# A change to a kernel

A Trainium2 kernel in raw Bass. Each change is traced through the code before it is run; then its result is given, and at the end why.

## The inputs

From the reference program:

~~~python
D_MODEL = 1024
BATCH = 1
SEQ = 1024
DEPTH = 1
N_MIXERS = 2
N_SB_LAYERS = (DEPTH + N_MIXERS - 1) // N_MIXERS
N_NSA_LAYERS = DEPTH // N_MIXERS
N_HEADS = 16
HEAD_DIM = 64
MIX_WIDTH = N_HEADS * HEAD_DIM
N_KV_HEADS = 4
GROUP = N_HEADS // N_KV_HEADS
SB_IN = 3 * MIX_WIDTH
NSA_IN = MIX_WIDTH + 6 * N_KV_HEADS * HEAD_DIM + 3 * N_HEADS
D_FF = ((8 * D_MODEL + 2) // 3 + 255) // 256 * 256
PLE_DIM = 256
Q_BLOCK = 128
REL_BUCKETS = 32
REL_MAX_DIST = 128
CMP_LEN = 32
CMP_STRIDE = 16
CMP_HIDDEN = 256
SEL_LEN = 64
SEL_TOPK = 16
WINDOW = 512
FORCED_SCORE = 100.0
EPS = 1e-6
_first_inputs = first_inputs
_narrow_inputs = first_inputs
EXPAND = 2
D_INNER = EXPAND * D_MODEL
D_CONV = D_INNER // 2
D_RET = D_INNER - D_CONV
RET_HEADS = 4
RET_QK_DIM = 256
RET_V_DIM = D_RET // RET_HEADS
CONV_WIDTH = 31
CHUNK = 128
ROPE_BASE = 10000.0
NORM_EPS = 1e-6
N_IN = 3 * D_CONV + 2 * RET_HEADS * RET_QK_DIM + 2 * D_RET
_first_inputs_2 = second_inputs
CHUNK_3 = 64
def setup_inputs(seed=0):
    out = dict(first_inputs(seed))
    for name, value in second_inputs(seed + 1).items():
        if name != "x":
            out[name + "_2"] = value
    for name, value in third_inputs(seed + 2).items():
        if name != "x":
            out[name + "_3"] = value
    return out
def setup_inputs(seed=0):
    import zlib
    import numpy as np
    out = dict(_drawn_inputs(seed))
    spreads = {}
    factors = {'conv_b_3': 2.71, 'ple_norm_w_3': 4.004}
    for name, (base, spread) in spreads.items():
        noise = np.random.default_rng([zlib.crc32(name.encode()), seed]).standard_normal(out[name].shape)
        drawn = base * np.exp(spread * noise) if base else spread * noise
        out[name] = __import__('jax').numpy.asarray(drawn.astype(out[name].dtype))
    for name, factor in factors.items():
        out[name] = (out[name] * factor).astype(out[name].dtype)
    return out
~~~

## The kernel

This version passes the check below. Parts that the changes do not touch are left out, as marked.

~~~python
from contextlib import ExitStack
import numpy as np
import concourse.bass as bass
from concourse import mybir
P = 128
D = 1024
KT = D // P
T = 1024
HALF = T // 2
F32 = mybir.dt.float32
F32R = mybir.dt.float32r
ACT = mybir.ActivationFunctionType
# ... lines 13 to 22 left out
CHUNKS = T // P
# ... lines 24 to 26 left out
S5_TAU, S5_H, S5_N = 8, 16, 64
# ... lines 28 to 32 left out
SSD_HEADS, SSD_P, SSD_GROUPS, SSD_N = 16, 64, 4, 128
SSD_TAPS = 4
# ... lines 35 to 156 left out
MATS = ["ident", "after", "upto", "ones", "span_end"]
# ... lines 158 to 193 left out
def units(name, i=None):
    return Count(i, UNITS[name], UNIT0[name])
def panels(name, i=None):
    return Count(i, PANELS[name], PANEL0[name])
def build(nc, ins, out, last=None):
# ... lines 199 to 203 left out
    with ctx:
        sems = {}
        def S(name):
            if name not in sems:
                sems[name] = ctx.enter_context(nc.semaphore(name))
            return sems[name]
        def sb(name, shape, dt=F32, stack=ctx):
            return stack.enter_context(nc.sbuf_tensor(name, shape, dt))
        def dram(name, shape):
            return nc.dram_tensor(name, shape, F32, kind="Internal").ap()
        banks = [ctx.enter_context(nc.psum_tensor(f"bank{b}", [P, 512], F32)) for b in range(2)]
# ... lines 215 to 225 left out
        da = sb("da", [P, CHUNKS, SSD_HEADS])
        msum = sb("msum", [P, 2 * P])
        with ExitStack() as st:
            rv = sb("rv", [P, 6, CHUNKS], F32, st)
            gs = sb("gs", [P, 2, 2, KT], F32, st)
            with ExitStack() as st1:
                r_col = sb("r_col", [P, 2, CHUNKS], F32, st1)
            gg = sb("gg", [P, KT], F32, st)
            vm = sb("vm", [P, CHUNKS], F32, st)
            r_row = sb("r_row", [P, T], F32, st)
        dtmp = sb("dtmp", [P, CHUNKS, SSD_HEADS])
        expA = sb("expA", [P, SSD_HEADS])
        modg = sb("modg", [P, KT])
        s5c = sb("s5c", [P, 12, S5_PAIRS])
        s5p = sb("s5p", [P, 2, S5_TAU + 1, S5_PAIRS])
# ... lines 241 to 247 left out
        M = {name: mats[:, i, :] for i, name in enumerate(MATS)}
        span_mask = mats[:, MATS.index("upto"):, :].rearrange("p n t -> p (n t)")
# ... lines 250 to 258 left out
        with ExitStack() as st:
# ... lines 260 to 262 left out
            vtok = sb("vtok", [P, 2, CHUNKS, 2 * P], F32, st)
# ... lines 264 to 295 left out
        with ExitStack() as st:
# ... lines 297 to 299 left out
            vt = sb("vt", [P, CHUNKS, 2 * P], F32, st)
# ... lines 301 to 314 left out
        with ExitStack() as st:
            spill = sb("spill", [P, 2, T], F32, st)
            xc = sb("xc", [P, 2, T + 16], F32, st)
            s5t = sb("s5t", [P, 2, 4, S5_TAU, S5_H], F32, st)
            pb = sb("pb", [P, 2, 4, S5_TAU, S5_H], F32, st)
            w1 = sb("w1", [P, 2, 2, 4, P], F32, st)
            dt_rows = w1[0:SSD_HEADS, 0, :, :, :].rearrange("p c q n -> p (c q n)")
            w3 = sb("w3", [P, 2, 8, S5_TAU, S5_H], F32, st)
# ... lines 323 to 328 left out
            dec = sb("dec", [P, 3, CHUNKS, SSD_HEADS], F32, st)
        s5 = h[:, :, :].rearrange("p k t -> p (k t)").rearrange("p (c q b) -> p c q b", c=2, q=S5_PAIRS)
        with ExitStack() as st:
            f = sb("f", [P, 2, 16, P], F32, st)
            zf = sb("zf", [P, 2, KT, P], F32, st)
            xt = sb("xt", [P, D], F32, st)
# ... lines 335 to 341 stand in the diff
            state = sb("state", [P, D], F32, st)
            ys = sb("ys", [P, D], F32, st)
            dd = sb("dd", [P, KT, P], F32, st)
            gz = sb("gz", [P, D], F32, st)
            sq2 = sb("sq2", [P, D], F32, st)
        with ExitStack() as st:
            y5 = sb("y5", [P, 2, T], F32, st)
            yg = sb("yg", [P, 2, T], F32, st)
            y5h = sb("y5h", [P, KT, T], F32R, st)
            y5l = sb("y5l", [P, KT, T], F32R, st)
        with ExitStack() as st:
            z5 = sb("z5", [P, 2, T], F32, st)
            sig5 = sb("sig5", [P, 2, HALF], F32, st)
            vt5 = sb("vt5", [P, 2, HALF], F32, st)
        vh, vl = xh[:, 0:4, :], xl[:, 0:4, :]
        gate_spill = dram("gate_spill", [2, KT, P, T])
# ... lines 358 to 367 stand in the diff
            return Count(None, c, b) if isinstance(i, int) else Count(i, c, b)
        def turns(eng, n):
            yield 0
# ... lines 371 to 383 left out
        def xbc_panel(e):
            return panels("xbc_first") + e if e < XBC_FIRST else panels("xbc") + (e - XBC_FIRST)
        def turn_unit(name, kind, i):
            return units(name) + TURN_UNIT[kind, i]
        def ret_unit(kind, hd):
            return units("ret") + RET_UNIT[kind, hd]
        def ret_panel(kind, hd):
            return panels("ret") + RET_PANEL[kind, hd]
        def a_unit(key):
            return units("attn") + ATTN_UNIT[key]
        def a_panel(key):
            return panels("attn") + ATTN_PANEL[key[:2]]
# ... lines 396 to 403 left out
        def _(sp):
            for s in range(2):
                sp.dma_start(raw[:, s].rearrange("p k n -> p (k n)"), wstream[s]).then_inc(S(f"panel_in{s}"), 16)
                sp.wait_ge(S(f"pair_in{2 * s + 1}"), 16)
            def stream(first, last):
                with sp.Fori(first // 2, last // 2) as i:
                    for s in range(2):
                        sp.wait_ge(S("panel_split"), i * 4 + (2 * s - 2))
                        sp.dma_start(raw[:, s].rearrange("p k n -> p (k n)"), wstream[i * 2 + s]).then_inc(
                            S(f"panel_in{s}"), 16)
            def stream_one(q):
                sp.wait_ge(S("panel_split"), split_count(q - 2, 1))
                sp.dma_start(raw[:, q % 2].rearrange("p k n -> p (k n)"), wstream[q]).then_inc(
# ... lines 417 to 428 left out
            else:
                q0 = PANEL0["s5_u"] + 4
                stream_around(2, q0)
                sp.wait_ge(S("norm_low"), SPLIT0["second_final"] + 2 * KT)
                sp.dma_start(bc[:, :, :, :, :].rearrange("p n a q h -> p n (a q h)"),
                             ins["s5_bc"].rearrange("n p a q h -> p n (a q h)")).then_inc(S("bc_in"), 16)
                u_channels = spills[0:KT].rearrange("k p x -> (k p) x").rearrange(
                    "(g h) (t b) -> h g t b", h=S5_H, t=S5_TAU)
                q1 = PANEL0["xbc_first"] + 2
                for q in range(q0, q1 + 6):
                    if q == q1:
                        for m in range(2):
                            sp.wait_ge(S(f"spilled{m}"), 4 * 16)
                    for tau in {q1: [0], q1 + 1: [1, 2], q1 + 2: [3, 4], q1 + 3: [5, 6], q1 + 4: [7]}.get(q, []):
                        sp.dma_start(u5[tau * S5_H:(tau + 1) * S5_H, :, :], u_channels[:, :, tau, :]
                                     ).then_inc(S("u5_in"), 16)
                    stream_one(q)
# ... lines 446 to 451 stand in the diff
                        sp.wait_ge(S("gz_ready"), c - 1)
                    t = slice(c * P, (c + 1) * P)
                    sp.dma_start(f[:, c % 2], spills[3 * KT:3 * KT + 16, :, t].rearrange("k p t -> p k t")
                                 ).then_inc(S(f"f_in{c % 2}"), 16)
                    for m in range(2 if c == 0 else 0):
                        sp.wait_ge(S(f"spilled{m}"), 16 * 20)
                    sp.dma_start(zf[:, c % 2], spills[2 * KT:3 * KT, :, t].rearrange("k p t -> p k t")
                                 ).then_inc(S(f"z_in{c % 2}"), 16)
                    if c == 1:
                        sp.wait_ge(S("s5_added"), KT)
                        for tau in range(S5_TAU):
                            sp.dma_start(y_spill.rearrange("(g h) t b -> h g t b", h=S5_H)[:, D // S5_H - 8:, tau, :],
                                         u5[tau * S5_H:(tau + 1) * S5_H, D // S5_H - 8:, :]).then_inc(S("y_last"), 16)
                stream(q2, n_panels)
            sp.wait_ge(S("stored"), 128)
        @block.gpsimd
        def _(pool):
            nc.gpsimd.memset(eps[:, :], EPS).then_inc(S("eps"), 1)
            def split(panel, freed, back, gains=None, halves=range(2)):
                slot = panel.b % 2
                pool.wait_ge(S(f"panel_in{slot}"), panel.half(1) * 16)
                if gains is not None:
                    pool.wait_ge(S("setup"), 32)
                    nc.gpsimd.tensor_tensor(raw[:, slot], raw[:, slot],
                                            col(gains, 0, KT).unsqueeze(2).broadcast_to([P, KT, P]), ALU.mult
# ... lines 477 to 479 left out
                for part in halves:
                    k = slice(part * SLABS, (part + 1) * SLABS)
                    if freed is not None and part == 0:
                        pool.wait_ge(S("unit_half"), freed.value(-back))
                    if freed is not None and part == 1:
                        pool.wait_ge(S("unit_done"), freed.value())
                    nc.gpsimd.tensor_copy(wh[:, slot, k], raw[:, slot, k]).then_inc(S("panel_high"), 1)
                    pool.wait_ge(S("panel_high"), split_count(panel.b, part) if panel.i is None else panel.double(part + 1))
                    nc.gpsimd.tensor_tensor(wl[:, slot, k], raw[:, slot, k], wh[:, slot, k].bitcast(F32),
                                            ALU.subtract).then_inc(S("panel_split"), 1)
            def turn(name, i, before):
# ... lines 491 to 496 left out
                for m, halves in order:
                    freed, back = before[m] if m < 2 else (units(name, i) + freed_after(name, i, m - 2),
                                                           PANEL_BACK[name][m - 2])
                    split(panels(name, i) + m, freed, back, "ssd_norm_w_3" if name == "ssd_out" else None, halves)
# ... lines 501 to 517 left out
        def _(pe):
# ... lines 519 to 537 left out
            def split_done(panel, part):
                pe.wait_ge(S("panel_split"), split_count(panel.b, part) if panel.i is None else panel.double(part + 1))
            def tile(unit, slot, slabs, rhs, between=None, split=None, panel=None):
                for th in range(2):
                    if th and between is not None:
                        between()
# ... lines 544 to 555 left out
            def tile_x(unit, panel, high=xh, low=xl, between=None, split=None):
                tile(unit, panel.b % 2, range(KT), [(high[:, k, :], low[:, k, :]) for k in range(KT)], between, split,
                     panel)
# ... lines 559 to 585 left out
                        mm = nc.tensor.transpose(banks[2 + c][:, p * P:(p + 1) * P], pb[:, c, p, :, :], M["ident"])
# ... lines 587 to 597 left out
            def s5_inputs(n):
                pe.wait_ge(S("w1_ready"), n + 1)
                pe.wait_ge(S("u5_in"), S5_TAU * 16)
# ... lines 601 to 618 left out
            def s5_outputs(n):
                pe.wait_ge(S("pc_ready"), n + 1)
                if n:
                    pe.wait_ge(S("s5_added"), n)
                else:
                    pe.wait_ge(S("s5_scanned"), 1)
                for q in range(8):
                    rows = slice(q % 2 * S5_N, (q % 2 + 1) * S5_N)
                    for c in range(2):
                        mm = nc.tensor.matmul(banks[4 + q % 2][:, q // 2 * P + 1:(q // 2 + 1) * P],
                                              pb[rows, c, q // 2, :, :], s5[rows, c, 4 * n + q // 2, 0:S5_BLOCKS - 1],
                                              start=c == 0, stop=c == 1, skip_group_check=True)
                mm.then_inc(S("s5_carried"), 1)
# ... lines 632 to 713 left out
                    mm = nc.tensor.matmul(banks[7][:, c:c + 1], r_row[:, c * P:(c + 1) * P], M["ident"][:, 0:1],
                                          start=c == 0, stop=True, skip_group_check=True)
# ... lines 716 to 861 left out
            def gate(name, split, norm):
                for p in range(KT):
                    tile_x(units(name) + 2 * p, panels(name) + p, split=split if p == 0 else None,
                           between=(lambda: norm_sum(norm, p - 2)) if p >= 2 else None)
# ... lines 866 to 885 left out
            def retention(n):
# ... lines 887 to 956 left out
                else:
                    pe.wait_ge(S("mean_acc"), KT)
                    for th in range(2):
                        nc.tensor.matmul(banks[MEAN_BANK + th][:, :], M["ones"], conv_sum[:, th * HALF:(th + 1) * HALF],
                                         start=True, stop=True).then_inc(S("mean_sum"), 1)
                for th in range(2):
                    pe.wait_ge(S("squares_added"), n * 2 + th + 1)
                    nc.tensor.matmul(banks[2 + th][:, :], M["ones"], qr[:, 0, th * HALF:(th + 1) * HALF],
# ... lines 965 to 976 left out
            def hidden_and_out(name, high, low, sem, norm, in_high=xh, in_low=xl, split=None):
                for kind, i in TURN_ORDER:
                    unit, panel = turn_unit(name, kind, i), panels(name) + TURN_PANEL[kind, i]
                    if kind == "in":
# ... lines 981 to 983 left out
                        for m in range(2):
                            tile_x(unit + 2 * m, panel + m, in_high, in_low)
# ... lines 986 to 994 left out
            if "s5_u" in run:
                plain("s5_u", "second_final", paired=True)
                for e in range(XBC_FIRST):
                    tile_x(xbc_unit(e), xbc_panel(e))
                pe.wait_ge(S("h_kept"), 4 * KT)
                for p in range(14):
                    name, m = ("s5_z", p) if p < 8 else ("ssd_z", p - 8)
                    tile_x(units(name) + 2 * m, panels(name) + m,
                           between=(lambda: s5_kernel(p)) if p < KT else None)
                    if 0 <= p - 1 < KT:
                        s5_inputs(p - 1)
                split_done(panels("dt") + 1, 1)
                for th in range(2):
                    bank_free(units("dt") + th)
                    t = slice(th * HALF, (th + 1) * HALF)
                    for k in range(KT):
                        slot = (PANEL0["dt"] + 1) % 2
                        mm = mm3(banks[th][0:SSD_HEADS, :], wh[:, slot, k, 0:SSD_HEADS], wl[:, slot, k, 0:SSD_HEADS],
# ... lines 1013 to 1016 left out
                def dt_turn():
                    for th in range(2):
                        evicted(pe, units("dt") + th)
                    for c in range(CHUNKS):
                        mm = nc.tensor.transpose(banks[2][:, c * SSD_HEADS:(c + 1) * SSD_HEADS],
                                                 dt_rows[:, c * P:(c + 1) * P], M["ident"][0:SSD_HEADS, 0:SSD_HEADS])
                    mm.then_inc(S("dt_step"), 1)
                def dec_sum():
                    pe.wait_ge(S("da_ready"), 1)
                    for r, name in enumerate(("upto", "after", "ones")):
# ... lines 1027 to 1032 stand in the diff
                        s5_outputs(n)
                    if e == DT_TURN:
                        dt_turn()
                    if e == DEC_SUM:
                        dec_sum()
# ... lines 1038 to 1046 stand in the diff
            def ssd_turn_b(c):
                if c:
                    pe.wait_ge(S("state_ready"), c + 1)
                for q in range(SSD_GROUPS):
                    mm = nc.tensor.transpose(banks[6][:, q * P:(q + 1) * P], f[:, c % 2, 8 + q, :], M["ident"])
                mm.then_inc(S("b_turned"), 1)
            def ssd_scores(c):
                for g in range(SSD_GROUPS):
# ... lines 1055 to 1070 stand in the diff
                else:
                    pe.wait_ge(S("dd_ready"), 1)
                for q in range(KT):
# ... lines 1074 to 1081 stand in the diff
                mm.then_inc(S("intra_done"), 1)
# ... lines 1083 to 1089 stand in the diff
                mm.then_inc(S("inter_done"), 1)
            def ssd_new(c):
                pe.wait_ge(S("xe_ready"), c + 1)
# ... lines 1093 to 1095 left out
                for g in range(SSD_GROUPS):
# ... lines 1097 to 1100 left out
            def ssd_turn_y(c):
                pe.wait_ge(S("ys_ready"), c + 1)
                for q in range(8):
                    mm = nc.tensor.transpose(banks[2 + q // 4][:, q % 4 * P:(q % 4 + 1) * P],
                                             ys[:, q * P:(q + 1) * P], M["ident"])
                mm.then_inc(S("y_turned"), 1)
            def ssd_sums(c):
                pe.wait_ge(S("state_ready"), c + 2)
                pe.wait_ge(S("ssd_square"), c + 1)
                for m in range(2):
                    mm = nc.tensor.matmul(banks[7][:, :], M["ones"],
                                          sq2[:, :].rearrange("p (g m t) -> p g m t", g=SSD_GROUPS, m=2)[:, :, m, :],
# ... lines 1113 to 1122 left out
            if "ssd_out" in run:
                all_evicted(pe, "z_last")
                pe.wait_ge(S("dec_ready"), 1)
# ... lines 1126 to 1132 stand in the diff
                    ssd_inter(c)
                    if c:
                        ssd_sums(c - 1)
                    ssd_intra(c)
                    ssd_new(c)
                    if c + 1 < CHUNKS:
                        ssd_turn_x(c + 1)
# ... lines 1140 to 1146 stand in the diff
                pe.wait_ge(S("ssd_low"), CHUNKS // 2)
                ssd_out_half(0, 0)
                ssd_sums(CHUNKS - 1)
                ssd_out_half(1, 0)
                pe.wait_ge(S("ssd_low"), CHUNKS)
                for m in range(2):
                    ssd_out_half(m, 1)
                with pe.Fori(1, TURNS["ssd_out"]) as i:
                    for m in range(2):
                        tile_x(units("ssd_out", i) + 2 * m, panels("ssd_out", i) + m)
# ... lines 1157 to 1163 left out
        def _(act):
# ... lines 1165 to 1169 left out
            def side_high(n):
                act.wait_ge(S("side_in"), 16 * n)
                A(ph[:, :, :], pf[:, :, :], ACT.Copy).then_inc(S("ph_ready"), 1)
            def norm_square(name, k, src=h, tile=None):
# ... lines 1174 to 1181 left out
                elif k >= 2:
                    act.wait_ge(S("norm_summed"), SUMMED0[name] + max(k - 1 - max(added - 1, 0), 0))
                A(nb["sq"][:, k % 2, :], src[:, tile, :], ACT.Square).then_inc(S("norm_square"), 1)
            def norm_root(name):
                if NORMS_OF[name] == 1:
                    load_functions(EXP_AND_LN)
                    for th in range(2):
# ... lines 1189 to 1191 left out
                        A(b, b, ACT.Ln, bias=eps[:, 0:1], scale=1.0 / D).then_inc(S("norm_root"), 1)
                        act.wait_ge(S("norm_root"), ROOT0[name] + th + 1)
                        A(to, b, ACT.Exp, scale=-0.5).then_inc(S("norm_spread"), 1)
# ... lines 1195 to 1197 left out
                A(rv[:, 0, :], banks[4][:, 0:CHUNKS], ACT.Sqrt, bias=eps[:, 0:1], scale=1.0 / D
                  ).then_inc(S("norm_root"), 1)
                if NORMS_OF[name] == 2:
                    act.wait_ge(S("norm_second"), sum(n == 2 and ROOT0[m] <= ROOT0[name] for m, n in NORMS))
                    A(rv[:, 3, :], rv[:, 2, :], ACT.Sqrt, bias=eps[:, 0:1], scale=1.0 / D
                      ).then_inc(S("norm_root"), 1)
            def norm_high(name, i, mode="split"):
# ... lines 1205 to 1207 left out
                if mode == "silu":
                    A(x, x, ACT.Silu, bias=col("conv_ln_b_2", k)).then_inc(S("norm_silu"), 1)
                    act.wait_ge(S("norm_silu"), i + 1)
                if mode == "mod":
                    mm = A(xh[:, k, t], x, ACT.Identity, bias=mod[:, k:k + 1])
                else:
                    mm = A(xh[:, k, t], x, ACT.Copy)
# ... lines 1215 to 1220 left out
            def attn_take(key):
# ... lines 1222 to 1224 left out
                if kind == "q":
# ... lines 1226 to 1229 left out
                    A(qT[:, i % 2, u * HALF:(u + 1) * HALF], banks[b][:, :], ACT.Copy, scale=HEAD_DIM ** -0.5
                      ).then_inc(S(f"bank_free{b}"), 1)
                else:
# ... lines 1233 to 1235 left out
                    for q in range(2):
                        mm = A(vtok[:, i % 2, 2 * u + q, :], banks[u % 2][:, q * 2 * P:(q + 1) * 2 * P], ACT.Copy,
                               scale=r_col[:, 0, 2 * u + q:2 * u + q + 1])
# ... lines 1239 to 1247 left out
            for k in range(KT):
                act.wait_ge(S(f"pair_in{k // 2}"), 16)
                A(xh[:, k, :], h[:, k, :], ACT.Copy, scale=col("norm_mix", k)).then_inc(S("norm_high"), 2)
# ... lines 1251 to 1278 left out
            def take_turned(g, c):
# ... lines 1280 to 1284 left out
                for a in range(2):
                    n = parts_before(g, c) + a
                    act.wait_ge(S("at_full"), n + 1)
                    A(at_[:, a, c * HALF:c * HALF + w], banks[6 + n % 2][:, :w], ACT.Copy).then_inc(S("at_ready"), 1)
# ... lines 1289 to 1310 left out
            if "ffn_first" in run:
# ... lines 1312 to 1322 left out
                def s5_functions():
                    act.wait_ge(S("s5_small_in"), 16)
                    A(s5c[:, 3, :], s5c[:, 2, :], ACT.Exp).then_inc(S("s5_act"), 1)
                    act.wait_ge(S("s5_angles"), 1)
                    A(s5c[:, 5, :], s5c[:, 4, :], ACT.Exp).then_inc(S("s5_act"), 1)
                    A(s5c[:, 7, :], s5c[:, 6, :], ACT.Sin).then_inc(S("s5_act"), 1)
                    A(s5c[:, 8, :], s5c[:, 6, :], ACT.Sin, scale=0.5).then_inc(S("s5_act"), 1)
# ... lines 1330 to 1433 left out
            def retention(n):
# ... lines 1435 to 1442 left out
                def keep_keys(c):
                    act.wait_ge(S("keys_and_state"), kept(c, 1))
                    A(ktok, banks[3][:, :], ACT.Copy).then_inc(S("keys_state_kept"), 1)
                def keep_state(c):
                    act.wait_ge(S("keys_and_state"), kept(c, 2))
                    A(ret_state, banks[2][:, :], ACT.Copy).then_inc(S("keys_state_kept"), 1)
                keep_keys(0)
                for c in range(RET_SPANS):
                    act.wait_ge(S("ret_values"), n * RET_SPANS + c + 1)
                    t, o = slice(c * RET_SPAN, (c + 1) * RET_SPAN), banks[6 + c % 2][:, :].rearrange("p (m t) -> p m t", m=2)
                    A(ot[:, :, t], o, ACT.Copy)
# ... lines 1454 to 1464 left out
                for th in range(2):
                    b = banks[2 + th][:, :]
                    act.wait_ge(S("ret_sum"), n * 2 + th + 1)
                    A(b, b, ACT.Ln, bias=eps[:, 0:1], scale=1.0 / RET_DIM).then_inc(S("r_spread"), 1)
                    act.wait_ge(S("r_spread"), n * 4 + 2 * th + 1)
                    A(b, b, ACT.Exp, scale=-0.5).then_inc(S("r_spread"), 1)
# ... lines 1471 to 1475 left out
                for th in range(2):
                    t = slice(th * HALF, (th + 1) * HALF)
                    for m in range(2):
                        act.wait_ge(S("ry_done"), n * 4 + (2 * th + m + 1))
                        A(rh[:, m, t], ot[:, m, t], ACT.Copy).then_inc(S("rh_ready"), 1)
# ... lines 1481 to 1497 left out
            if "pw" in run:
# ... lines 1499 to 1502 left out
                def pw_high(i, u):
                    m, th = pair_tile(u, i == 0)
                    evicted(act, turn_unit("pw", "in", i) + u)
                    A(yh[:, 2 * (i % 2) + m, th * HALF:(th + 1) * HALF], yt[:, u % 2, :], ACT.Copy
# ... lines 1507 to 1526 left out
            def spill_tile(unit, m, th, u, func, permuted):
# ... lines 1528 to 1530 left out
                if permuted:
                    q = S5_BLOCKS // 2
                    o = spill[:, m, :].rearrange("p (t b) -> p b t", t=S5_TAU)[:, th * q:(th + 1) * q, :]
                    b = b.rearrange("p (b t) -> p b t", t=S5_TAU)
                A(o, b, func).then_inc(S(f"bank_free{bank}"), 1)
            def spill_tiles(name, first, func, permuted=False, paired=False):
                for i in turns(act, 4):
# ... lines 1538 to 1543 left out
                    for m in range(2):
# ... lines 1545 to 1548 left out
                            for th in range(2):
                                spill_tile(unit, m, th, 2 * m + th, func, permuted)
                        for th in range(2):
# ... lines 1552 to 1564 stand in the diff
                spill_tiles("s5_u", 0, ACT.Copy, True, True)
                act.wait_ge(S("h_kept"), 4 * KT)
                act.dma_start(h_spill[:, :, :], h[:, :, :]).then_inc(S("h_moved"), 16)
                def s5_kernel(n):
# ... lines 1569 to 1571 left out
                    for par in range(2):
                        mm = A(gm[:, :, :].rearrange("p (q a) h -> p a q h", a=2)[:, par],
                               banks[6 + par][:, 0:4 * S5_H].rearrange("p (q h) -> p q h", h=S5_H), ACT.Copy)
# ... lines 1575 to 1580 left out
                    for tau in range(S5_TAU):
                        rows = (tau + 1) * S5_H
                        act.dma_start(w3[0:rows, n % 2, :, tau, :], gm[P - rows:P]).then_inc(S("w3_in"), 16)
                    for c in range(2):
                        mm = A(w1[:, n % 2, c], banks[2 + c][:, :].rearrange("p (q n) -> p q n", n=P), ACT.Copy)
                    mm.then_inc(S("w1_ready"), 1)
                def s5_inputs(n):
# ... lines 1588 to 1590 left out
                    for c in range(2):
                        mm = A(s5[:, c, 4 * n:4 * n + 4, :], banks[4 + c][:, :].rearrange("p (q b) -> p q b", b=P),
                               ACT.Copy)
                    mm.then_inc(S("s5_stored"), 1)
                def y_store(n):
                    act.wait_ge(S("s5_added"), n + 1)
                    for tau in range(S5_TAU):
# ... lines 1598 to 1607 left out
                def first_tap(e):
# ... lines 1609 to 1613 left out
                    A(spill[:, e % 2, :], xc[:, e % 2, 0:T], ACT.Identity, bias=col("conv_b_3", e),
                      scale=col("conv_w_3", e * SSD_TAPS)).then_inc(S("x_first"), 1)
                def take_xbc(e):
                    if e >= 2:
                        act.wait_ge(S("xo_ready"), e - 1)
                    for th in range(2):
                        produced(act, xbc_unit(e) + th)
                        A(xc[:, e % 2, SSD_TAPS - 1 + th * HALF:SSD_TAPS - 1 + (th + 1) * HALF], banks[th][:, :],
                          ACT.Copy).then_inc(S(f"bank_free{th}"), 1)
# ... lines 1623 to 1643 left out
                for th in range(2):
                    produced(act, units("dt") + th)
                    A(dt_rows[:, th * HALF:(th + 1) * HALF], banks[th][0:SSD_HEADS, :], ACT.Copy
                      ).then_inc(S(f"bank_free{th}"), 1)
                def softplus():
                    act.wait_ge(S("dt_step"), 2)
                    A(dtmp[:, :, :], dt[:, :, :], ACT.Abs).then_inc(S("dt_step"), 1)
                    load_functions(EXP_AND_LN)
                    act.wait_ge(S("dt_step"), 3)
                    A(dtmp[:, :, :], dtmp[:, :, :], ACT.Exp, scale=-1.0).then_inc(S("dt_step"), 1)
                    act.wait_ge(S("dt_step"), 4)
                    A(dtmp[:, :, :], dtmp[:, :, :], ACT.Ln, bias=1.0).then_inc(S("dt_step"), 1)
                    A(expA[:, :], col("A_log_3", 0, 16), ACT.Exp).then_inc(S("dt_step"), 1)
                for e in range(XBC_FIRST, 16):
# ... lines 1658 to 1663 stand in the diff
                        produced(act, unit + th)
                        A(z_tiles[m][:, th * HALF:(th + 1) * HALF], banks[th][:, :], ACT.Silu
                          ).then_inc(S(f"bank_free{th}"), 1)
                        if m == 0 and th == 0:
                            silu(15)
                    for th in range(2):
                        evicted(act, unit + th)
# ... lines 1671 to 1682 stand in the diff
                act.wait_ge(S("x_turned"), c + 1)
                if c:
                    act.wait_ge(S("xd_ready"), c)
                for q in range(2):
                    mm = A(xt[:, q * 512:(q + 1) * 512], banks[q][:, :], ACT.Copy)
                mm.then_inc(S("xt_ready"), 1)
            def ssd_exp(c):
                if c == 0:
# ... lines 1691 to 1700 stand in the diff
                    act.wait_ge(S("new_done"), c)
                A(bt[:, :], banks[6][:, :], ACT.Copy).then_inc(S("bt_ready"), 1)
            def ssd_square(c):
# ... lines 1704 to 1707 left out
            def ssd_root(c):
                act.wait_ge(S("ssd_sum"), c + 1)
                A(banks[7][:, :], banks[7][:, :], ACT.Ln, bias=eps[:, 0:1], scale=SSD_GROUPS / D
                  ).then_inc(S("rs_log"), 1)
                act.wait_ge(S("rs_log"), c + 1)
                A(banks[7][:, :], banks[7][:, :], ACT.Exp, scale=-0.5).then_inc(S("rs_ready"), 1)
            def ssd_high(c):
                act.wait_ge(S("gn_ready"), c + 1)
# ... lines 1716 to 1721 stand in the diff
                act.dma_start(h[:, :, :], h_spill[:, :, :]).then_inc(S("h_moved"), 16)
                ssd_take_b(0)
                for part in range(2):
                    ssd_steps(1, part)
                for c in range(CHUNKS):
                    if c + 1 < CHUNKS:
# ... lines 1728 to 1731 left out
                    if c + 2 < CHUNKS:
                        ssd_steps(c + 2, 0)
                    ssd_root(c)
                    if c + 2 < CHUNKS:
                        ssd_steps(c + 2, 1)
                    ssd_high(c)
            if "glu" in run:
                act.wait_ge(S("ssd_low"), CHUNKS)
                def y5_load(k):
                    if k == KT - 1:
                        act.wait_ge(S("y_last"), S5_TAU * 16)
# ... lines 1743 to 1746 left out
                for k in range(KT):
# ... lines 1748 to 1750 left out
                    A(yg[:, k % 2, :].rearrange("p (b t) -> p b t", t=S5_TAU),
                      y5[:, k % 2, :].rearrange("p (t b) -> p b t", t=S5_TAU), ACT.Gelu_apprx_tanh
# ... lines 1753 to 1756 left out
                    A(y5h[:, k, :], yg[:, k % 2, :], ACT.Copy).then_inc(S("yg_high"), 1)
                act.wait_ge(S("yg_low"), KT)
                all_evicted(act, "ssd_out")
                for i in range(4):
# ... lines 1761 to 1765 left out
                    for m in range(2):
                        for th in range(2):
# ... lines 1768 to 1771 left out
                            A(sig5[:, th, :], banks[th][:, :], ACT.Sigmoid, bias=col("s5_b_glu_3", 2 * i + m)
                              ).then_inc(S(f"bank_free{th}"), 1)
                        for th in range(2):
# ... lines 1775 to 1778 left out
                            A(vh[:, 2 * (i % 2) + m, th * HALF:(th + 1) * HALF], vt5[:, th, :], ACT.Copy
# ... lines 1780 to 1795 left out
        def _(dve):
# ... lines 1797 to 1819 left out
            def norm_inverse(name):
# ... lines 1821 to 1824 left out
                V.tensor_tensor(rv[:, 2, :], rv[:, 2, :], banks[4][:, KT:KT + CHUNKS], ALU.mult
# ... lines 1826 to 1829 left out
            def norm_split(name, gain, mode="split", src=h, taken={}):
                hn, n0 = nb["hn"], SPLIT0[name]
                spread = 2 * INV0[name]
                def scale(i):
# ... lines 1834 to 1892 left out
            link(V.tensor_copy(own_key[:, T - P:T], M["ident"]))
# ... lines 1894 to 2178 left out
            def shift_values(hd, u):
                v, mean = vt[:, 2 * u:2 * u + 2, :], vm[:, 2 * u:2 * u + 2]
                dve.wait_ge(S("v_centered"), 8 * hd + 2 * u + 1)
# ... lines 2182 to 2304 left out
            if "s5_u" in run:
# ... lines 2306 to 2365 left out
                def within_run(j):
                    shape = [P, 2, S5_PAIRS, S5_RUNS]
                    a = [powers_a[:, c, :, 0:1].unsqueeze(1).broadcast_to(shape) for c in range(2)]
                    advance(runs[:, :, :, :, j], runs[:, :, :, :, j - 1], a, shape)
                def next_run(g):
                    shape = [P, 2, S5_PAIRS, S5_RUN]
                    a = [powers_a[:, c].unsqueeze(1).broadcast_to(shape) for c in range(2)]
                    advance(runs[:, :, :, g, :], runs[:, :, :, g - 1, S5_RUN - 1:S5_RUN].broadcast_to(shape), a, shape,
                            g == S5_RUNS - 1)
                link(V.tensor_copy(s5q[:, :, :, 0], s5p[:, :, S5_TAU, :]))
                m = 1
                while m < S5_RUN:
                    last_ = [s5q[:, c, :, m - 1:m].broadcast_to([P, S5_PAIRS, m]) for c in range(2)]
# ... lines 2379 to 2394 left out
                def step_widths():
                    dve.wait_ge(S("dt_step"), 6)
                    V.scalar_tensor_tensor(dt[:, :, :], dt[:, :, :], 0.0, dtmp[:, :, :], ALU.max, ALU.add
                                           ).then_inc(S("dt_step"), 1)
                    dve.wait_ge(S("dt_step"), 7)
                    V.scalar_tensor_tensor(da[:, :, :], dt[:, :, :], -1.0,
                                           expA[:, :].unsqueeze(1).broadcast_to([P, CHUNKS, SSD_HEADS]), ALU.mult,
                                           ALU.mult).then_inc(S("da_ready"), 1)
# ... lines 2403 to 2418 left out
                for e in range(XBC_FIRST, 16):
# ... lines 2420 to 2427 left out
                    if e == DT_TURN:
                        dve.wait_ge(S("dt_step"), 1)
                        V.tensor_tensor(dt[:, :, :], banks[2][:, 0:P].rearrange("p (c h) -> p c h", h=SSD_HEADS),
                                        col("dt_bias_3", 0, 16).unsqueeze(1).broadcast_to([P, CHUNKS, SSD_HEADS]), ALU.add
# ... lines 2432 to 2437 left out
            def per_head(t, q):
                return t[:, 8 * q:8 * q + 8].unsqueeze(2).broadcast_to([P, 8, SSD_P])
            def ssd_weigh_x(c):
                dve.wait_ge(S("xt_ready"), c + 1)
# ... lines 2442 to 2458 left out
            def ssd_mask(c):
                dve.wait_ge(S("bc_done"), c + 1)
                V.tensor_tensor(sm[:, :, :], banks[4][:, :].rearrange("p (g t) -> p g t", t=P),
# ... lines 2462 to 2472 stand in the diff
                    dve.wait_ge(S("y_turned"), c)
                for q in range(2):
                    mm = V.tensor_tensor(heads(ys, q), banks[4 + q][:, :].rearrange("p (h d) -> p h d", d=SSD_P),
# ... lines 2476 to 2492 left out
            gz4 = gz[:, :].rearrange("p (g m t) -> p g m t", g=SSD_GROUPS, t=P)
# ... lines 2494 to 2502 left out
            def ssd_scale(c):
                dve.wait_ge(S("rs_ready"), c + 1)
                V.tensor_tensor(gz4, gz4, banks[7][:, :].rearrange("p (g t) -> p g t", t=P).unsqueeze(2).broadcast_to(
                    [P, SSD_GROUPS, 2, P]), ALU.mult).then_inc(S("gn_ready"), 1)
# ... lines 2507 to 2510 left out
            if "ssd_out" in run:
# ... lines 2512 to 2514 left out
                dve.wait_ge(S("y_stored"), (KT - 1) * S5_TAU * 16)
                V.memset(state[:, :], 0.0).then_inc(S("state_ready"), 1)
                V.tensor_tensor(dd[:, :, :], M["ident"].unsqueeze(1).broadcast_to([P, KT, P]),
                                col("ssd_D_3", 0, KT).unsqueeze(2).broadcast_to([P, KT, P]), ALU.mult
# ... lines 2519 to 2521 left out
                for c in range(CHUNKS):
# ... lines 2523 to 2526 left out
                    if c + 1 < CHUNKS:
                        ssd_weigh_x(c + 1)
                    ssd_gate(c)
                    if c + 1 < CHUNKS:
# ... lines 2531 to 2534 left out
                ssd_low(CHUNKS - 1)
# ... lines 2536 to 2581 left out
def lay_out(a):
# ... lines 2583 to 2620 left out
    for kind, hd in RET_ORDER:
# ... lines 2622 to 2651 left out
        elif name in ("dt_bias_3", "A_log_3"):
# ... lines 2653 to 2656 left out
    upto = row <= column
# ... lines 2658 to 2677 left out
    for hd in range(RET_HEADS):
# ... lines 2679 to 2698 left out
~~~

## The check

Each version is built for the chip and then run in the instruction-level simulator with its race detector on. The run must end, and the outputs must be finite and agree with the reference within bounds. A version can fail by a data race, a semaphore race, a deadlock, NaN or inf, wrong values, a read of memory that it has not written, or a refusal by the build. The simulator fills memory that was never written with NaN and refuses most reads of bytes that still belong to an earlier tile.

## Change 1, to the kernel above

~~~diff
--- before.py
+++ after.py
@@ -335,7 +335,7 @@
             bt = sb("bt", [P, SSD_GROUPS * P], F32, st)
             xd = sb("xd", [P, D], F32, st)
             xe = sb("xe", [P, D], F32, st)
-            mt = sb("mt", [P, SSD_HEADS, P], F32, st)
+            csb = sb("csb", [P, 2, SSD_HEADS, P], F32, st)
             lt = sb("lt", [P, SSD_HEADS, P], F32, st)
             z_tiles = [xd, xe]
             sm = sb("sm", [P, SSD_GROUPS, P], F32, st)
@@ -358,10 +358,11 @@
         conv_spill = dram("conv_spill", [KT, P, T])
         spills = dram("spills", [3 * KT + 16, P, T])
         y_spill = dram("y_spill", [D, S5_TAU, S5_BLOCKS])
+        cs_rows = dram("cs_rows", [P, P])
         h_spill = dram("h_spill", [P, KT, T])
         wstream = ins["wstream"]
         block = ctx.enter_context(nc.Block())
-        seg_banks = [5, 0, 1, 5]
+        cs_turned = msum[:, 0:P]
         def settled(eng):
             eng.wait_ge(S("setup"), 32)
         def at(i, c, b):
@@ -446,6 +447,14 @@
                 q2 = PANEL0["ssd_out"] + 2
                 stream(q1 + 6, q2)
                 for c in range(CHUNKS):
+                    if c >= 2:
+                        sp.wait_ge(S("lt_ready"), 4 * (c - 1))
+                    elif c == 0:
+                        sp.wait_ge(S("cs_stored"), 16)
+                        sp.wait_ge(S("pc_ready"), KT)
+                    sp.dma_start(csb[:, c % 2].rearrange("p h t -> p (h t)"),
+                                 cs_rows.rearrange("(c h) t -> c (h t)", c=CHUNKS)[c:c + 1].broadcast_to(
+                                     [P, SSD_HEADS * P])).then_inc(S("csb_in"), 16)
                     for m in range(2 if c == 0 else 0):
                         sp.wait_ge(S(f"spilled{m}"), 16 * 19)
                     if c >= 2:
@@ -1027,6 +1036,10 @@
                         mm = nc.tensor.matmul(banks[3][:, r * P:(r + 1) * P], M[name],
                                               da[:, :, :].rearrange("p c h -> p (c h)"), start=True, stop=True)
                     mm.then_inc(S("dec_sum"), 1)
+                def cs_turn():
+                    pe.wait_ge(S("cs_kept"), 1)
+                    nc.tensor.transpose(banks[2][:, 0:P], dtmp[:, :, :].rearrange("p c h -> p (c h)"), M["ident"]
+                                        ).then_inc(S("dec_sum"), 1)
                 def within_xbc(e):
                     n = S5_OUT_AFTER.get(e - 2)
                     if n is not None:
@@ -1038,9 +1051,15 @@
                 for e in range(XBC_FIRST, 16):
                     tile_x(xbc_unit(e), xbc_panel(e), between=lambda: within_xbc(e))
                 for m in range(2):
-                    tile_x(units("z_last") + 2 * m, panels("z_last") + m, between=lambda: s5_outputs(6 + m))
+                    def within_z():
+                        if m == 0:
+                            cs_turn()
+                        s5_outputs(6 + m)
+                    tile_x(units("z_last") + 2 * m, panels("z_last") + m, between=within_z)
             def ssd_turn_x(c):
                 pe.wait_ge(S(f"f_in{c % 2}"), (c // 2 + 1) * 16)
+                if c:
+                    pe.wait_ge(S("xt_ready"), c)
                 for q in range(8):
                     mm = nc.tensor.transpose(banks[q // 4][:, q % 4 * P:(q % 4 + 1) * P], f[:, c % 2, q, :], M["ident"])
                 mm.then_inc(S("x_turned"), 1)
@@ -1055,16 +1074,6 @@
                     mm = nc.tensor.matmul(banks[4][:, g * P:(g + 1) * P], f[:, c % 2, 8 + g, :], f[:, c % 2, 12 + g, :],
                                           start=True, stop=True)
                 mm.then_inc(S("bc_done"), 1)
-            def ssd_decays(c):
-                pe.wait_ge(S("mt_ready"), c + 1)
-                for q in range(4):
-                    if q == 1:
-                        pe.wait_ge(S("xt_ready"), c + 1)
-                    if q == 3:
-                        pe.wait_ge(S("lt_ready"), 4 * c + 1)
-                    nc.tensor.matmul(banks[seg_banks[q]][:, :], M["after"],
-                                     mt[:, 4 * q:4 * q + 4, :].rearrange("p h t -> p (h t)"),
-                                     start=True, stop=True).then_inc(S("seg_done"), 1)
             def ssd_direct(c):
                 if c:
                     pe.wait_ge(S("gz_ready"), c)
@@ -1074,8 +1083,9 @@
                     nc.tensor.matmul(banks[2 + q // 4][:, q % 4 * P:(q % 4 + 1) * P], f[:, c % 2, q, :], dd[:, q, :],
                                      start=q % 4 == 0, stop=False, skip_group_check=True)
             def ssd_intra(c):
-                pe.wait_ge(S("w_masked"), c + 1)
                 for hd in range(SSD_HEADS):
+                    if hd % 4 == 0:
+                        pe.wait_ge(S("w_masked"), 4 * c + hd // 4 + 1)
                     mm = nc.tensor.matmul(banks[2 + hd // 8][:, hd % 8 * SSD_P:(hd % 8 + 1) * SSD_P], lt[:, hd, :],
                                           xd[:, hd * SSD_P:(hd + 1) * SSD_P], start=False, stop=True,
                                           skip_group_check=True)
@@ -1083,7 +1093,6 @@
             def ssd_inter(c):
                 pe.wait_ge(S("state_ready"), c + 1)
                 pe.wait_ge(S("sm_ready"), c + 1)
-                pe.wait_ge(S("lt_ready"), 4 * c + 4)
                 for g in range(SSD_GROUPS):
                     mm = nc.tensor.matmul(banks[4 + g // 2][:, g % 2 * 256:(g % 2 + 1) * 256], f[:, c % 2, 12 + g, :],
                                           state[:, g * 256:(g + 1) * 256], start=True, stop=True)
@@ -1126,7 +1135,6 @@
                 ssd_turn_x(0)
                 pe.wait_ge(S("s5_added"), KT)
                 ssd_scores(0)
-                ssd_decays(0)
                 ssd_turn_b(0)
                 ssd_direct(0)
                 for c in range(CHUNKS):
@@ -1140,7 +1148,6 @@
                     ssd_turn_y(c)
                     if c + 1 < CHUNKS:
                         ssd_scores(c + 1)
-                        ssd_decays(c + 1)
                         ssd_turn_b(c + 1)
                         ssd_direct(c + 1)
                 split_done(panels("ssd_out") + 1, 1)
@@ -1552,13 +1559,11 @@
                             evicted(act, unit + pair_unit(m, th, together))
                         act.dma_start(spills[n * 2 + (first + m)], spill[:, m, :]).then_inc(S(f"spilled{m}"), 16)
             def ssd_steps(c, part):
-                act.wait_ge(S("da_ready"), 1)
-                if c:
-                    act.wait_ge(S("seg_done"), 4 * c)
+                act.wait_ge(S("csb_in"), 16 * c + 16)
                 for hd in range(8 * part, 8 * part + 8):
-                    mm = A(mt[:, hd, :], M["upto"], ACT.Copy, scale=da[:, c, hd:hd + 1])
-                if part:
-                    mm.then_inc(S("mt_ready"), 1)
+                    mm = A(csb[:, c % 2, hd, :], csb[:, c % 2, hd, :], ACT.Abs, bias=dtmp[:, c, hd:hd + 1])
+                    if hd % 4 == 3:
+                        mm.then_inc(S("lt_spans"), 1)
             if "s5_u" in run:
                 norm_highs("second_final", taken={
                     PAIR_TAKEN[m]: lambda m=m: spill_tile(units("s5_u"), m, 0, m, ACT.Copy, True) for m in range(2)})
@@ -1658,6 +1663,9 @@
                     take_xbc(e)
                     if e == DT_SOFT:
                         softplus()
+                act.wait_ge(S("dec_sum"), 1)
+                A(dtmp[:, :, :].rearrange("p c h -> p (c h)"), banks[3][:, 0:P], ACT.Copy, scale=-1.0
+                  ).then_inc(S("cs_kept"), 1)
                 for m in range(2):
                     unit = units("z_last") + 2 * m
                     for th in range(2):
@@ -1671,12 +1679,12 @@
                     act.wait_ge(S(f"spilled{m}"), 16 * 19)
                     act.dma_start(spills[KT + 14 + m], z_tiles[m][:, :]).then_inc(S(f"spilled{m}"), 16)
                     if m == 0:
-                        act.wait_ge(S("pc_ready"), KT)
-                        for part in range(2):
-                            ssd_steps(0, part)
                         y_store(6)
+                        act.wait_ge(S("dec_sum"), 2)
+                        A(cs_turned, banks[2][:, 0:P], ACT.Copy, scale=-1.0).then_inc(S("cs_kept"), 1)
+                        act.wait_ge(S("cs_kept"), 2)
+                        act.dma_start(cs_rows[:, :], cs_turned).then_inc(S("cs_stored"), 16)
                 load_functions(EXP_AND_LN)
-                act.wait_ge(S("dec_sum"), 1)
                 A(dec[:, :, :, :].rearrange("p r c h -> p (r c h)"), banks[3][:, 0:3 * P], ACT.Exp
                   ).then_inc(S("dec_ready"), 1)
             def ssd_take_x(c):
@@ -1691,10 +1699,10 @@
                     act.wait_ge(S("y_stored"), (KT - 1) * S5_TAU * 16)
                 else:
                     act.wait_ge(S("intra_done"), c)
-                for q in range(4):
-                    act.wait_ge(S("seg_done"), 4 * c + q + 1)
-                    A(lt[:, 4 * q:4 * q + 4, :], banks[seg_banks[q]][:, :].rearrange("p (h t) -> p h t", t=P),
-                      ACT.Exp).then_inc(S("lt_ready"), 1)
+                for g in range(SSD_GROUPS):
+                    act.wait_ge(S("lt_spans"), 4 * c + g + 1)
+                    A(lt[:, 4 * g:4 * g + 4, :], csb[:, c % 2, 4 * g:4 * g + 4, :], ACT.Exp, scale=-1.0
+                      ).then_inc(S("lt_ready"), 1)
             def ssd_take_b(c):
                 act.wait_ge(S("b_turned"), c + 1)
                 if c:
@@ -1716,6 +1724,8 @@
                 A(xh[:, :, c * P:(c + 1) * P], gz[:, :].rearrange("p (k t) -> p k t", t=P), ACT.Copy
                   ).then_inc(S("ssd_high"), 1)
             if "ssd_out" in run:
+                for part in range(2):
+                    ssd_steps(0, part)
                 ssd_take_x(0)
                 ssd_exp(0)
                 act.wait_ge(S("s5_carried"), KT)
@@ -2462,11 +2472,12 @@
                                 M["upto"].unsqueeze(1).broadcast_to([P, SSD_GROUPS, P]), ALU.mult
                                 ).then_inc(S("sm_ready"), 1)
             def ssd_weights(c):
-                dve.wait_ge(S("lt_ready"), 4 * c + 4)
                 dve.wait_ge(S("sm_ready"), c + 1)
-                l4 = lt[:, :, :].rearrange("p (g h) t -> p g h t", g=SSD_GROUPS)
-                V.tensor_tensor(l4, l4, sm[:, :, :].unsqueeze(2).broadcast_to([P, SSD_GROUPS, 4, P]), ALU.mult
-                                ).then_inc(S("w_masked"), 1)
+                for g in range(SSD_GROUPS):
+                    dve.wait_ge(S("lt_ready"), 4 * c + g + 1)
+                    l4 = lt[:, 4 * g:4 * g + 4, :]
+                    V.tensor_tensor(l4, l4, sm[:, g, :].unsqueeze(1).broadcast_to([P, 4, P]), ALU.mult
+                                    ).then_inc(S("w_masked"), 1)
             def ssd_output(c):
                 dve.wait_ge(S("inter_done"), c + 1)
                 if c:
~~~

### Trace

1. Hunks in order.
   - Allocation: `mt` [P,16,128] (8 KiB per partition) becomes `csb` [P,2,16,128] (16 KiB).
   - DRAM `cs_rows` [128,128] is added; `seg_banks` goes; `cs_turned = msum[:, 0:P]`.
   - SP: per chunk, a broadcast DMA into `csb[:, c % 2]`, semaphore `csb_in`.
   - PE: `cs_turn` transposes `dtmp` into bank 2 and increments `dec_sum` again; `within_z` calls it. `ssd_turn_x` gains an `xt_ready` wait.
   - PE: `ssd_decays` goes; `ssd_intra` waits per group; `ssd_inter` loses its `lt_ready` wait.
   - ACT: `ssd_steps` becomes Abs in place on `csb` with `lt_spans`; `dtmp` is overwritten from bank 3; `cs_turned` is filled and stored; `ssd_steps(0)` moves; `ssd_exp` reads `csb`.
   - DVE: `ssd_weights` works per group, and `w_masked` counts four per chunk.

2. Arithmetic. Is the decay the same? `dec_sum` forms `upto.T @ da` in `banks[3][:, 0:P]`, with `upto = row <= column`, an inclusive running sum cs over tokens. `scale=-1.0` makes `dtmp[s]` = -cs[s]. The transpose gives -cs with rows (c h), and the second `scale=-1.0` makes `cs_turned` = cs. `csb + bias` is cs[t]-cs[s], and exp(-|.|) equals exp(cs[t]-cs[s]) for t >= s because `da` carries factor -1.0. For t < s it is finite and `sm`, multiplied by `upto`, is zero there. The values hold.

3. Shape of the broadcast. `cs_rows.rearrange("(c h) t -> c (h t)")[c:c+1]` is [1,2048], broadcast to [128,2048]; the target row is 16*128 = 2048 fp32. Row c*16+h agrees with the (c h) transpose.

4. `dtmp` overwrite. Is a reader still active? `step_widths` reads `dtmp` for `dt`, then waits `dt_step` 7 before `da`, which raises `da_ready`. PE waits `da_ready` before `dec_sum`, and ACT waits `dec_sum` 1 before the write. That chain closes it.

5. `dec_sum` and `cs_kept`. PE's second `dec_sum` follows its wait on `cs_kept` 1, which ACT raises after its wait on `dec_sum` 1. ACT then waits 2, raises `cs_kept` to 2, waits for it and issues the store. Each increment is ordered after the lower wait. The later `Exp` of bank 3 lost `dec_sum` 1, but the same queue waited earlier.

6. Deadlock in z_last? PE runs first-half matmuls, then `cs_turn` needs `cs_kept` 1. ACT needs xbc tiles and `dec_sum`, both already issued by PE in `XBC_FIRST..15`. `s5_outputs(6)` follows, feeding `y_store(6)`; ACT's `dec_sum` 2 wait comes afterwards. No cycle.

7. Bank 2. ACT reads the transpose and waits `cs_kept` 2 before raising `dec_ready` later; PE waits `dec_ready` before `ssd_direct(0)`. Ordered.

8. Removed PE waits.
   - The old `xt_ready` inside `ssd_decays` protected banks 0 and 1. Now `ssd_turn_x(c)` has `xt_ready >= c`; for c = 1 that is ACT's copy of chunk 0.
   - `lt_ready` in `ssd_inter` protected bank 5, previously holding segments; nothing but inter output is printed there now. Its previous reader, `ssd_output(c-1)`, precedes `ys_ready`, which `ssd_turn_y(c-1)` awaits. Bank 4 keeps `sm_ready`.
   - `ssd_intra` waits 4c+1, 4c+2, 4c+3, 4c+4 for heads 0, 4, 8, 12, one DVE increment per group. The counts agree.

9. Reuse of `csb`. For c = 2 SP waits `lt_ready` 4, meaning all four Exps of chunk 0 have read slot 0. For c = 7 it waits 24, the last Exp of chunk 5. Within ACT, `lt_spans` 4c+g+1 orders Abs before Exp. Slot reuse is sound.

10. SP progress. `ssd_steps(2, 0)` in ACT's trip 0 needs `csb_in` 48; SP's DMA 2 needs `lt_ready` 4 from `ssd_exp(0)`, issued before that loop. Trip 5 needs DMA 7, released by Exp 5. It moves.

11. Bytes under `csb`. From the stack base: `f` 16384, `zf` 8192, `xt` 4096, `bt` 2048, `xd` and `xe` 4096 each, so `csb` spans 38912 to 55296. Slot 1 is 47104 to 55296, formerly `lt`. `ssd_exp(0)` waits `y_stored` (KT-1)*S5_TAU*16 before writing `lt`, suggesting S5 storage beneath. DMA 1 has no such wait on SP; in the chunk loop only `pc_ready`, `cs_stored` and `spilled` precede it. Whether `u5` lies there is in left-out allocations, so this stays a possible data race. The grown stack total, 86016 bytes against 77824, also cannot be set against the full space.

12. `csb_in`: can a wait be met by the wrong DMA? DMA 0 is issued after `cs_stored` 16 and `pc_ready` KT. SP then waits on `spilled0` and `spilled1` (304, then 320) and issues the `f` and `zf` loads. At c = 1 neither branch of `if c >= 2 ... elif c == 0` applies, so DMA 1 is issued without any wait on DMA 0's completion or on ACT's consumption. Both add 16 to `csb_in`.

13. ACT's first wait is `csb_in` 16*0+16 = 16. The z spills that SP awaits are issued by ACT before `ssd_steps(0)`, so they do not prove that ACT passed the wait; nor do they prove DMA 0 landed. The Trainium skill (DMA: Bandwidth & Descriptors) says engines of a DMA finish independently, each adding one, and two DMAs in flight on one semaphore can let 16 be reached with the earlier one incomplete. Queue order on SP does not close this. For example, 10 increments of DMA 0 and 6 of DMA 1 meet the wait.

14. Compare neighbours: `f_in{c % 2}` and `z_in{c % 2}` are split by slot for the same two-deep loads. `u5_in` and `y_last` are single semaphores, but their waits ask for the complete total. `csb_in` has an intermediate wait with two DMAs open. For DMA 2, `lt_ready` 4 orders it after ACT's wait of 16 but not after `csb_in` 32, so DMAs 1 and 2 can overlap too.

15. Weighing: the arithmetic, PSUM reuse and progress close. The shared `csb_in` is an unordered increment visible in printed lines on the first chunk. The slot 1 overlay and the space total are only possible faults. The forecast is a semaphore race at the wait for `csb_in` 16, with a data race as the alternative.

Verdict before the run: it fails with a semaphore race (chance of passing: 17 in 100).

### Result

The version failed with a semaphore race.

~~~text
SemaphoreRace: SP (I-201) increments semaphore 112:csb_in from 16 to 32 and is not ordered after Activation (I-21029)'s wait for it >= 16, which can be met by SP (I-194) (incremented it to 16) and also by this update: on hardware the wait may pass after either.
~~~

## Trying a fix

Steps 12 to 14 found it: SP I-201 is chunk 1's load, I-194 chunk 0's, and Activation I-21029 the wait for 16. Each `csb` slot needs its own count. Step 11's overlay, likely `u5`, needs `y_stored` before slot 1 and `y_last` before the shifted tail tiles.

~~~diff
--- before.py
+++ after.py
@@ -453,7 +453,9 @@
                         sp.wait_ge(S("cs_stored"), 16)
                         sp.wait_ge(S("pc_ready"), KT)
+                    else:
+                        sp.wait_ge(S("y_stored"), (KT - 1) * S5_TAU * 16)
                     sp.dma_start(csb[:, c % 2].rearrange("p h t -> p (h t)"),
                                  cs_rows.rearrange("(c h) t -> c (h t)", c=CHUNKS)[c:c + 1].broadcast_to(
-                                     [P, SSD_HEADS * P])).then_inc(S("csb_in"), 16)
+                                     [P, SSD_HEADS * P])).then_inc(S(f"csb_in{c % 2}"), 16)
                     for m in range(2 if c == 0 else 0):
                         sp.wait_ge(S(f"spilled{m}"), 16 * 19)
@@ -1560,5 +1562,5 @@
                         act.dma_start(spills[n * 2 + (first + m)], spill[:, m, :]).then_inc(S(f"spilled{m}"), 16)
             def ssd_steps(c, part):
-                act.wait_ge(S("csb_in"), 16 * c + 16)
+                act.wait_ge(S(f"csb_in{c % 2}"), (c // 2 + 1) * 16)
                 for hd in range(8 * part, 8 * part + 8):
                     mm = A(csb[:, c % 2, hd, :], csb[:, c % 2, hd, :], ACT.Abs, bias=dtmp[:, c, hd:hd + 1])
@@ -2525,4 +2527,5 @@
                 ssd_mask(0)
                 dve.wait_ge(S("y_stored"), (KT - 1) * S5_TAU * 16)
+                dve.wait_ge(S("y_last"), S5_TAU * 16)
                 V.memset(state[:, :], 0.0).then_inc(S("state_ready"), 1)
                 V.tensor_tensor(dd[:, :, :], M["ident"].unsqueeze(1).broadcast_to([P, KT, P]),
~~~

Chunks 0 and 1 now count apart. Chunk c's load from 2 on follows `lt_ready` 4(c-1), raised after ACT's wait for the same slot's previous load, so no increment is uncounted and unordered. Both added waits ask for full totals, and SP reaches `y_last` without work from the chunk loop, so a deadlock is unlikely. The remaining risk is the 8192 bytes by which the stack grew: `sq2` could meet `dec`, whose place is not printed. Chance of passing: 72 in 100.

The patched version passed the check.

The run confirms that the patch cures the race in `csb_in`; the patched version was not run on a chip. The waits on `y_stored` and `y_last` guess at left-out allocations, were not tested alone and add order that may not be needed. Step 11 raised only slot 1, not the tail tiles. DVE's `state` memset and its chunk loop give up their overlap with the last `y_spill` stores.

## Why change 1 failed

The rule is one semaphore per in-flight slot, from the Trainium skill (DMA: Bandwidth & Descriptors). A chip is exposed too: the Abs could read partly unwritten `csb` rows (not run). Before the change no DMA filled this tile: ACT wrote `mt` itself, held back by `seg_done` until PE had used the previous chunk's values.

The trace in hindsight. The forecast was right. Steps 12 and 13 decided it. Step 9's "Slot reuse is sound" assumes that ACT's wait for `csb_in` proves the slot's load has landed; with the shared count, chunk 0's load could still be writing slot 0 when the Abs reads it. Step 14 is right that "DMAs 1 and 2 can overlap too": ACT's printed order runs `ssd_steps(1, part)` for both parts, with its wait for 32, only after `ssd_exp(0)` has raised `lt_ready` to 4. Step 8's "nothing but inter output is printed there now" holds only within the chunk loop: `s5_outputs` also writes `banks[4 + q % 2]`, bank 5 included, but PE's wait for `s5_added` KT before `ssd_scores(0)` orders that use, so the step's conclusion stands. Step 11 rested on left-out allocations; the patched version loads slot 1 only after `y_stored` reaches 896, so it lacks the unguarded form. The space doubt is settled: the failing version was built and simulated.

When several DMA loads share one semaphore and a consumer waits for intermediate counts, check for each such wait that the issue of every load it does not count is ordered after that wait, or after that full count has arrived; otherwise add that order, or give each slot its own semaphore and make the same check within each slot.
